# A change to a kernel

A Trainium2 kernel in raw Bass. Each change is traced through the code before it is run; then its result is given, and at the end why.

## The inputs

From the reference program:

~~~python
D_MODEL = 1024
BATCH = 1
SEQ = 256
DEPTH = 2
N_HEADS = 16
HEAD_DIM = D_MODEL // N_HEADS
N_KV_GROUPS = 4
HEADS_PER_GROUP = N_HEADS // N_KV_GROUPS
N_BRANCH = 3
CMP_LEN = 32
CMP_STRIDE = 16
CMP_HIDDEN = 4 * HEAD_DIM
SLC_LEN = 64
SLC_TOP_N = 16
WINDOW = 512
Q_BLOCK = 64
D_FF = 2816
CONV_WIDTH = 3
RMS_EPS = 1e-6
NEG_INF = -1e30
FORCE_SCORE = 1e30
GRID_W = 64
CTX_LEN = 256
N_MIXERS = 3
Q_BLOCK_2 = 128
ROPE_BASE = 10000.0
NORM_EPS = 1e-6
DIFF_DH = 64
DIFF_HEADS = D_MODEL // (2 * DIFF_DH)
GQA_DH = 128
GQA_HEADS = D_MODEL // GQA_DH
GQA_KV_HEADS = max(GQA_HEADS // 4, 1)
GQA_GROUP = GQA_HEADS // GQA_KV_HEADS
GLA_HEADS = 4
GLA_DK = D_MODEL // 2
GLA_DV = D_MODEL
GLA_DK_H = GLA_DK // GLA_HEADS
GLA_DV_H = GLA_DV // GLA_HEADS
GLA_GATE_RANK = 16
GLA_TAU = 16.0
GLA_CHUNK = 64
FFN_HIDDEN = ((8 * D_MODEL // 3 + 255) // 256) * 256
N_A = len(range(0, DEPTH, N_MIXERS))
N_B = len(range(1, DEPTH, N_MIXERS))
N_C = len(range(2, DEPTH, N_MIXERS))
def setup_inputs(seed=0):
    out = dict(first_inputs(seed))
    for name, value in second_inputs(seed + 1).items():
        if name != "x":
            out[name + "_2"] = value
    return out
def setup_inputs(seed=0):
    import zlib
    import numpy as np
    out = dict(_drawn_inputs(seed))
    spreads = {}
    factors = {'ada_b': 2.814,
     'kv_norm_g': 3.07,
     'kv_ada_b': 8.0,
     'cmp_pos': 3.199,
     'ada_b_2': 5.0,
     'norm1_g_2': 8.0,
     'norm2_g_2': 8.0,
     'diff_q_norm_2': 8.0,
     'diff_k_norm_2': 8.0,
     'diff_lambda_q1_2': 64.0,
     'diff_lambda_k1_2': 64.0,
     'diff_lambda_q2_2': 8.0,
     'diff_lambda_k2_2': 8.0,
     'diff_subln_2': 8.0,
     'gqa_q_norm_2': 8.0,
     'gqa_k_norm_2': 8.0}
    for name, (base, spread) in spreads.items():
        noise = np.random.default_rng([zlib.crc32(name.encode()), seed]).standard_normal(out[name].shape)
        drawn = base * np.exp(spread * noise) if base else spread * noise
        out[name] = jnp.asarray(drawn.astype(out[name].dtype))
    for name, factor in factors.items():
        out[name] = (out[name] * factor).astype(out[name].dtype)
    return out
~~~

## The kernel

This version passes the check below. Parts that the changes do not touch are left out, as marked.

~~~python
from contextlib import ExitStack, contextmanager
import concourse.bass as bass
import numpy as np
from concourse import mybir
F32 = mybir.dt.float32
F32R = mybir.dt.float32r
ALU = mybir.AluOpType
ACT = mybir.ActivationFunctionType
AX_X = mybir.AxisListType.X
P = 128
D = 1024
KC = D // P
# ... lines 13 to 24 left out
CMP_LEN, CMP_STRIDE = 32, 16
N_CMP = (SEQ - CMP_LEN) // CMP_STRIDE + 1
NB = GROUPS * N_CMP
MASKED = -1e30
GELU_SCALE = (2.0 / np.pi) ** 0.5
GRID_W = 64
LAMBDA_INIT = 0.2
# ... lines 32 to 38 stand in the diff
        self.marks = {}
        self.now = {}
    def done(self, ins, sem, label=None, by=1):
        ins.then_inc(sem, by)
# ... lines 43 to 48 left out
def trace(nc, t, io, out, stop):
    ctx = ExitStack()
    with ctx:
# ... lines 52 to 68 left out
        cols = sb("cols", [P, 512])
# ... lines 70 to 78 left out
        bank_all = ctx.enter_context(nc.psum_tensor("bank", [P, 8, 512], F32))
        bank = [bank_all[:, i, :] for i in range(8)]
# ... lines 81 to 85 left out
        lo_done = sem("lo_done")
# ... lines 87 to 89 left out
        ada_sum = sem("ada_sum")
        ada_col = sem("ada_col")
# ... lines 92 to 109 left out
        col_at = {}
# ... lines 111 to 131 left out
        def rv(v):
            return v if v < CMP_AT else v + 1
        def made_by_dve(m):
            return [v for s in subs if s["dv"] for v in range(s["v"], s["v"] + s["nvec"]) if rv(v) < m]
# ... lines 136 to 143 left out
        def acc_base(v):
            return 8 * len(made_by_dve(rv(v)))
        def mv(s, j):
            return VECS.index(s["v0"] + j)
        def bias_col(p):
            v = VECS[p]
            if v < 9:
                return col_at["ada_b"] + v * KC
            if v < 11:
                return col_at["kv_ada_b"] + (v - 9) * KC
            if v < 20:
                return col_at["ada_b"] + (v - 2) * KC
            return col_at["ada_b_2"] + (v - 20) * KC
        def ada_src(p):
            v = VECS[p]
            if v < 9:
                return io["ada_w"][0], v
            if v < 11:
                return io["kv_ada_w"], v - 9
            if v < 20:
                return io["ada_w"][1], v - 11
            return io["ada_w_2"][(v - 20) // 6], (v - 20) % 6
        def norm_col(layer, sub, which):
            return col_at["norm_g"] + ((layer * 3 + sub) * 2 + which) * KC
        plan = [("prologue",)]
        N = dict(unit=0, vec=2, chunk=0, bstep=0, silu=0, step=[0, 0, 0])
        def add(kind, w_in, w_out, T, nvec, v0, g_pre, g_post, weight, steps, parts, bsteps, Td=None):
            hb, slots = (2048, 0) if len(subs) in (4, 5, 6) else (0, 0 if (Td or T) == 512 else 2048)
            s = dict(n=len(subs), kind=kind, Td=Td or T, hb=hb, slots=slots, A=1 if len(subs) == 4 else 0, xb=0 if T == 256 and len(subs) not in (3, 4) else 4, cs=(1, 0) if kind == "diff" else (0, 1),
                     ks=[3, 4, 5, 6, 7, 0, 1, 2] if kind == "diff" else list(range(KC)), w_in=w_in, w_out=w_out, T=T, v=N["vec"], nvec=nvec, v0=v0, dv=len(subs) in (0, 2, 4, 6), u=N["unit"], c=N["chunk"],
                     b=N["bstep"], sc=N["silu"], sb=list(N["step"]), g_pre=g_pre, g_post=g_post, weight=weight,
                     post=g_post is not None, units=steps * parts, bsteps=bsteps)
            N["unit"] += steps * parts + bsteps
            N["vec"] += nvec
            N["chunk"] += 2 * steps if kind in ("ffn", "conv") else 0
            N["bstep"] += bsteps
            if kind == "ffn":
                N["silu"] += 2 * steps
            for q in range(parts if kind in ("ffn", "conv") else 0):
                N["step"][q] += steps
            subs.append(s)
        subs = []
        half, one = 0.5, 1.0
        add("ffn", io["ffn_w_in"][0, 0], io["ffn_w_out"][0, 0], 256, 5, 0, norm_col(0, 0, 0), norm_col(0, 0, 1), half, 11, 2, 11)
        add("conv", io["a_w_in"][0], io["a_w_out"][0], 256, 2, 3, norm_col(0, 1, 0), norm_col(0, 1, 1), one, 4, 3, 4)
# ... lines 189 to 198 stand in the diff
        def x_mark(si, tt):
            prev = si - 1
            while prev >= 0 and (not subs[prev]["bsteps"] or tt >= subs[prev]["Td"] // P):
                prev -= 1
            return None if prev < 0 else (f"s{prev}", "x", tt, 1)
        n_units = subs[-1]["u"] + subs[-1]["units"] + subs[-1]["bsteps"]
# ... lines 205 to 208 left out
        def for_b(eng, s, f):
            if s["bsteps"] == FC // 2 and not s["dv"]:
# ... lines 211 to 217 left out
            else:
                for j in range(s["bsteps"]):
                    f(j, None)
# ... lines 221 to 227 stand in the diff
        nsa_slots = []
        for J in range(len(nsa_jobs) + 7):
            if 0 <= J - 2 < len(nsa_jobs):
                nsa_slots += [("t", J - 2, kt) for kt in range((nsa_jobs[J - 2][3] + P - 1) // P)]
# ... lines 232 to 238 stand in the diff
            return 2.0 ** (-8.0 * (g * R + r + 1) / HEADS)
        flat_gate = gate_b[:, :, :].rearrange("p c d -> p (c d)")
        flat_diag = diag[:, :, :].rearrange("p h d -> p (h d)")
        flat_ada = ada[:, :, :].rearrange("p s n -> p (s n)")
        flat_astat = astat[:, :, :, :].rearrange("p b k r -> p (b k r)")
        class Wide:
            def __init__(w, s):
# ... lines 246 to 248 left out
                w.rope = io["rope64"] if w.diff else io["rope128"]
# ... lines 250 to 283 left out
        def gate_bank(s, h):
            return bank[h if s["kind"] in ("nsa", "gqa") else 4 + h if s["kind"] == "conv" else 6 + h]
# ... lines 286 to 317 left out
        def h_at(buf, s, k, tt, n=1):
# ... lines 319 to 363 left out
        def _(sp):
            def load_unit(u, src, k, i=None, per=0, n=None):
                s = u % RING
                if u >= RING or i is not None:
                    sp.wait_ge(lo_done, u - RING + 1 + (0 if i is None else i * per))
                dst = stage[:, s, 0:k * (n or UNIT // k)].rearrange("p (k n) -> p k n", k=k)
                sp.dma_start(dst, src).then_inc(w_landed[s], 16)
            def load_vec(v, src, j, half, i=None):
                for q in (2 * half, 2 * half + 1):
# ... lines 373 to 376 left out
                    if n >= ADA_RING or i is not None:
                        back = ring_free(n - ADA_RING + (0 if i is None else VEC_UNITS))
                        per = 8 if back[0] is acc_s else VEC_UNITS
                        sp.wait_ge(back[0], back[1] if i is None else back[1] - per + i * per)
                    c0 = j * D if i is None else i * D + j * D
                    a = src[q * 2 * P:(q + 1) * 2 * P, bass.ds(c0, D)].rearrange("(k p) n -> p k n", p=P)
                    sp.dma_start(ada[:, s, :].rearrange("p (k n) -> p k n", k=2), a).then_inc(ada_landed[s], 16)
            def col_unit(w, c0):
                return w[:, bass.ds(c0, WCOL)].rearrange("(k p) n -> p k n", p=P)
            def row_unit(w, r0):
                return w[bass.ds(r0, 2 * P), :].rearrange("(k p) n -> p k n", p=P)
# ... lines 388 to 398 left out
            sp.dma_start(xs[:, 0:2, :], io["x"][0].rearrange("(t p) d -> p t d", p=P)).then_inc(x_landed, 16)
            load_vec(0, *ada_src(0), 0)
            for k in range(RING):
                load_unit(k, subs[0]["w_in"][:, k % 2 * FF + k // 2 * WCOL:k % 2 * FF + (k // 2 + 1) * WCOL].rearrange("(k p) n -> p k n", p=P), KC)
            load_vec(0, *ada_src(0), 1)
            load_vec(1, *ada_src(1), 0)
            load_vec(1, *ada_src(1), 1)
            def load_cmp(kv):
                for q in range(2):
                    n = CMP_AT * VEC_UNITS + 2 * kv + q
                    sp.wait_ge(*ring_free(n - ADA_RING))
                    src = io["cmp_w1"][kv][q * D:(q + 1) * D, :].rearrange("(c p) h -> p c h", p=P)
                    sp.dma_start(ada[:, n % ADA_RING, :].rearrange("p (c h) -> p c h", c=KC), src).then_inc(ada_landed[n % ADA_RING], 16)
            cmp_late = []
            def load_tables(s):
                w = Wide(s)
                prev = subs[s["n"] - 1]
                sp.wait_ge(pe_s, t.at((f"s{prev['n']}", "gate", prev["Td"] // 256 - 1, 1)))
# ... lines 417 to 419 left out
                for k in range(2):
                    src = io[w.norms[k]][0].partition_broadcast(P).unsqueeze(1).broadcast_to([P, w.hh, w.dh])
                    sp.dma_start(flat_diag[:, 512 + k * 256:768 + k * 256].rearrange("p (h d) -> p h d", d=w.dh),
                                 src).then_inc(tables_landed, 16)
                if w.diff:
                    for k, name in enumerate(("q1", "k1", "q2", "k2")):
                        sp.dma_start(lam_in[:, k, :], io[f"diff_lambda_{name}_2"][0].partition_broadcast(P)).then_inc(lam_landed, 16)
            def b_units(s, u):
                def one_unit(j, i):
                    r0 = j * 2 * P if i is None else i * (RING * 2 * P) + j * 2 * P
                    load_unit(u + j, row_unit(s["w_out"], r0), 2, i, RING)
                    if s["dv"] and s["nvec"] == 5 and j == 1:
                        load_vec(s["v"] + 3, *ada_src(s["v"] + 3), 1)
                    if s["dv"] and s["nvec"] == 5 and j in (6, 10):
                        load_vec(s["v"] + 4, *ada_src(s["v"] + 4), j // 10)
                for_b(sp, s, one_unit)
# ... lines 436 to 442 stand in the diff
                            c1 = FF + k * WCOL if i is None else i * (3 * WCOL) + (FF + k * WCOL)
                            if i is not None or u + 2 * k >= RING:
                                load_unit(u + 2 * k, col_unit(s["w_in"], c0), KC, i, 6)
                            if i is not None or u + 2 * k + 1 >= RING:
                                load_unit(u + 2 * k + 1, col_unit(s["w_in"], c1), KC, i, 6)
# ... lines 448 to 453 stand in the diff
                        load_unit(u + 2 * k, col_unit(s["w_in"], k * WCOL), KC)
                        load_unit(u + 2 * k + 1, col_unit(s["w_in"], FF + k * WCOL), KC)
                        if s["nvec"] == 5 and k == 9:
                            load_vec(s["v"] + 3, *ada_src(s["v"] + 3), 0)
                    b_units(s, u + 22)
                elif s["kind"] == "conv":
                    sp.dma_start(w2[:, :, :], io["cmp_w2"].rearrange("k (h p) d -> p (k h) d", p=P)).then_inc(late_landed, 16)
                    sp.dma_start(xs[:, 2:4, :], io["ctx_2"][0].rearrange("(t p) d -> p t d", p=P)).then_inc(late_landed, 16)
                    halves = {2: (0, 0), 3: (0, 1), 6: (1, 0), 9: (1, 1)}
                    for n in range(12):
                        load_unit(u, col_unit(s["w_in"], (1, 2, 0)[n % 3] * D + n // 3 * WCOL), KC)
                        u += 1
                        if n in halves:
                            vi, half = halves[n]
                            load_vec(s["v"] + vi, *ada_src(s["v"] + vi), half)
                    b_units(s, u)
                elif s["kind"] in ("kv", "nsa", "diff", "gqa"):
                    if s["kind"] in ("diff", "gqa"):
                        load_tables(s)
                    for k in range(s["units"]):
                        if s["kind"] == "nsa" and k == 4:
# ... lines 475 to 482 left out
                    if s["kind"] == "nsa":
                        for k in range(s["nvec"]):
                            for half in range(2):
                                load_vec(s["v"] + k, *ada_src(s["v"] + k), half)
            for tt in range(2):
                sp.wait_ge(dve_s, t.at(x_mark(len(subs), tt)))
# ... lines 489 to 491 left out
        def _(pool):
# ... lines 493 to 537 left out
            def nsa_pool(tag):
                for i, (g_, tt, br, nk) in enumerate(nsa_jobs):
# ... lines 540 to 543 left out
                    if br == 0:
                        pool.wait_ge(pool_s, t.at((tag, "add", c - 1)))
                    t.done(g.tensor_tensor(o_sum[k % 2], o_sum[k % 2], o_add[c % 2], ALU.add), pool_s, (tag, "add", c))
# ... lines 547 to 558 left out
        def _(act):
            a = nc.scalar
            def split(n, i=None, per=0):
                if i is None and n >= n_units:
                    return
                s = n % RING
                k = 0 if i is None else i * per
                act.wait_ge(w_landed[s], 16 * (n // RING + 1) + (0 if i is None else i * (16 * per // RING)))
                if n >= RING or i is not None:
                    act.wait_ge(w_used, n - RING + 1 + k)
                a.copy(w_hi[:, s, :], stage[:, s, :]).then_inc(hi_done, 1)
            def mid_split(s, j, i=None, first=False):
                T = s["Td"]
# ... lines 572 to 590 left out
                a.copy(h_hi[:, o + slot * 2 * T:o + (slot + 1) * 2 * T], mid[:, bass.ds(c, 2 * T)]).then_inc(mhi_done, 1)
# ... lines 592 to 682 left out
            def gate(s, tag, c):
                for h in range(2):
                    act.wait_ge(pe_s, t.at((tag, "gate", c, h)))
                    t.done(a.copy(gate_b[:, c, h * 512:(h + 1) * 512], gate_bank(s, h)[:, :]), act_s, (tag, "gateb", c, h))
# ... lines 687 to 747 left out
            def wide_act(s, tag):
# ... lines 749 to 752 left out
                for n in range(s["units"] + 1):
# ... lines 754 to 778 left out
                    if 0 <= i < w.nk:
                        act.wait_ge(pe_s, t.at((tag, "ut", i)))
                        for c in range(2):
                            k = w.tiles(i) * P
                            if w.diff and i == 0 and c == 0:
                                act.wait_ge(*ring_free(rv(s["v"] - 1) * VEC_UNITS + 3))
# ... lines 785 to 847 left out
            act.wait_ge(dve_s, t.at("cols"))
# ... lines 849 to 853 left out
            for si, s in enumerate(subs):
# ... lines 855 to 860 left out
                T = s["T"]
                if s["kind"] == "ffn":
                    def step(j, i=None):
                        per = 6
# ... lines 865 to 897 left out
                def turn_over(j, i):
                    if i is not None or j + 1 < s["bsteps"]:
                        mid_split(s, j + 1, i)
                    if i is not None or j + AHEAD < s["bsteps"]:
                        split(s["u"] + s["units"] + j + AHEAD, i, RING)
                    if j == 0 and i is None and s["kind"] in ("nsa", "gqa"):
                        gate(s, tag, 0)
                    if j == 1 and i is None and early_half(nxt):
                        first_half(s, nxt)
                nxt = subs[si + 1] if si + 1 < len(subs) else None
                table(ACT.Sqrt)
                for_b(act, s, turn_over)
            boundary(subs[-1], None)
        @block.vector
        def _(dve):
            v = nc.vector
            def split(n, i=None, per=0):
                if i is None and n >= n_units:
                    return
                s = n % RING
                dve.wait_ge(hi_done, n + 1 + (0 if i is None else i * per))
                v.tensor_tensor(w_lo[:, s, :], stage[:, s, :], w_hi[:, s, :].bitcast(F32), ALU.subtract).then_inc(lo_done, 1)
            def mid_split(s, j, i=None):
                T = s["Td"]
# ... lines 922 to 926 left out
                v.tensor_tensor(h_lo[:, r], mid[:, bass.ds(c, 2 * T)], h_hi[:, r].bitcast(F32), ALU.subtract).then_inc(mlo_done, 1)
            def vec_row(vi, i=None, z=4):
                dve.wait_ge(ada_used, ring_free(rv(vi) * VEC_UNITS + 3)[1] + (0 if i is None else i * VEC_UNITS))
                v.tensor_copy(ada_row[:, :], bank[z][:, :]).then_inc(ada_rowed, 1)
            def vec_col(vi, i=None, z=5, o=0):
                dve.wait_ge(ada_sum, rv(vi) + 1 + (0 if i is None else i))
                src = bank[z][:, o:o + 16].rearrange("p (c s h) -> p s h c", c=4, s=2)
                for st in range(2):
                    if i is None:
                        dst, b = modv[:, vi, 8 * st:8 * st + 8], cols[:, bias_col(vi):bias_col(vi) + 8]
                    else:
                        flat = modv[:, :, :].rearrange("p v c -> p (v c)")
                        dst = flat[:, bass.ds(i * 16 + (vi * 16 + 8 * st), 8)]
                        b = cols[:, bass.ds(i * 8 + bias_col(vi), 8)]
                    ins = v.tensor_tensor(dst.rearrange("p (h c) -> p h c", h=2), src[:, st], b.rearrange("p (h c) -> p h c", h=2), ALU.add)
                ins.then_inc(ada_col, 1)
            def acc_ops(vi, ks, i=None):
                b = 0 if VECS[vi] < 20 else 1
                for kk in ks:
                    q, k = kk // 2, kk % 2
                    n = rv(vi) * VEC_UNITS + q
# ... lines 948 to 950 left out
                    if kk == 0:
                        dve.wait_ge(ada_sum, rv(vi) + (0 if i is None else i))
                        ins = v.tensor_scalar(acc, w, cond[:, b, kk, 0:1], None, ALU.mult)
                    else:
                        dve.wait_ge(acc_s, acc_base(vi) + kk + (0 if i is None else i * 8))
                        ins = v.scalar_tensor_tensor(out=acc, in0=w, scalar=cond[:, b, kk, 0:1], in1=acc, op0=ALU.mult, op1=ALU.add)
                    ins.then_inc(acc_s, 1)
            def acc_col(vi, z, i=None):
                dve.wait_ge(ada_sum, rv(vi) + (1 if i is None else i))
                src = bank[z][:, 0:32].rearrange("p (c j) -> p c j", j=4)[:, :, 0]
                if i is None:
# ... lines 962 to 968 stand in the diff
                for st in range(s["T"] // 256):
                    g = cols[:, s["g_pre"]:s["g_pre"] + 8]
                    t.done(v.scalar_tensor_tensor(out=modc[:, s["A"], 8 * st:8 * st + 8], in0=modv[:, mv(s, 1), 8 * st:8 * st + 8],
                                                  scalar=1.0, in1=g, op0=ALU.add, op1=ALU.mult), dve_s, (tag, "A", st))
            def mean(kind, tt, src, mark):
                dve.wait_ge(act_s, t.at(src))
                t.done(v.tensor_scalar(st(kind, tt, 2), st(kind, tt, 0), 1.0 / D, EPS, ALU.mult, ALU.add), dve_s, mark)
            def inverse(kind, tt, src, mark):
                dve.wait_ge(act_s, t.at(src))
                t.done(v.reciprocal(st(kind, tt, 4), st(kind, tt, 3)), dve_s, mark)
                dve.wait_ge(dve_s, t.at(mark))
            def y_update(s, tt):
# ... lines 981 to 995 left out
                for h in range(2):
                    x = xs[:, tt, h * 512:(h + 1) * 512]
                    dve.wait_ge(dve_s, t.at((tag, "upd", tt, h)))
                    if s["post"]:
                        t.done(v.scalar_tensor_tensor(out=x, in0=upd(h), scalar=st(0, tt, 4), in1=x, op0=ALU.mult, op1=ALU.add),
                               dve_s, (tag, "x", tt, h))
                    else:
                        t.done(v.tensor_tensor(x, upd(h), x, ALU.add), dve_s, (tag, "x", tt, h))
# ... lines 1004 to 1012 left out
            def affine(s, k, tt, src_tag):
                tag = f"s{s['n']}"
                dve.wait_ge(pe_s, t.at((src_tag, "tr", tt, k // 4)))
                if s["A"]:
                    if tt:
                        dve.wait_ge(pool_s, t.at((tag, "lo", group_of(s, k, 0), 0)))
                    else:
                        dve.wait_ge(pool_s, t.at((src_tag, "lo", group_of(subs[s["n"] - 1], k, 0), 0)))
                        dve.wait_ge(pool_s, t.at((src_tag, "lo", group_of(subs[s["n"] - 1], k, 1), 1)))
                t.done(v.tensor_scalar(h32(s, k, tt), xt(s, tt, k), modc[:, s["A"], k:k + 1], modv[:, mv(s, 0), k:k + 1], ALU.mult, ALU.add),
# ... lines 1023 to 1037 left out
            def boundary(prev, s):
# ... lines 1039 to 1045 left out
                one = [lambda k=k, tt=tt: affine(s, k, tt, tag) for tt in range(2) for k in range(KC)]
# ... lines 1047 to 1065 left out
            def gate(s, tag, st):
                if st == 0:
                    dve.wait_ge(ada_col, rv(mv(s, 2)) + 1)
                gv = modv[:, mv(s, 2), 8 * st:8 * st + 8]
                if s["post"]:
                    t.done(v.scalar_tensor_tensor(out=modc[:, 2, 8 * st:8 * st + 8], in0=gv, scalar=s["weight"],
                                                  in1=cols[:, s["g_post"]:s["g_post"] + 8], op0=ALU.mult, op1=ALU.mult), dve_s, (tag, "G", st))
                    gv = modc[:, 2, 8 * st:8 * st + 8]
                    dve.wait_ge(dve_s, t.at((tag, "G", st)))
                for h in range(2):
                    if st:
                        dve.wait_ge(pe_s, t.at((tag, "gate", st - 1, h)))
                    for k in range(4):
                        ins = v.tensor_scalar(diag[:, h, k * P:(k + 1) * P], ident[:, :], gv[:, 4 * h + k:4 * h + k + 1], None, ALU.mult)
                    t.done(ins, dve_s, (tag, "diag", st, h))
            def kv_dve(s, tag):
# ... lines 1082 to 1095 left out
                for kv in range(2):
                    for c in range(16):
                        dve.wait_ge(dve_s, t.at((tag, "ev", kv, 1)))
                        src = kc2[:, kv, :, 2 * c:2 * c + CMP_STRIDE * (N_CMP - 1) + 1:CMP_STRIDE]
# ... lines 1100 to 1113 left out
                v.scalar_tensor_tensor(out=gT, in0=hx2, scalar=1.0, in1=hx, op0=ALU.add, op1=ALU.mult).then_inc(ada_col, 1)
            def nsa_dve(s, tag):
# ... lines 1116 to 1128 left out
                for J in range(len(jobs) + 8):
                    if 0 <= J - 4 < len(jobs):
# ... lines 1131 to 1140 left out
                        else:
                            dst = o_add[c % 2]
                            if c >= 2:
                                dve.wait_ge(pool_s, t.at((tag, "add", c - 2)))
# ... lines 1145 to 1194 left out
            def wide_dve(s, tag):
# ... lines 1196 to 1198 left out
                dve.wait_ge(tables_landed, 64 if w.diff or subs[0]["kind"] == "gqa" else 128)
# ... lines 1200 to 1263 left out
            def diff_dve(s, tag, w):
# ... lines 1265 to 1268 left out
                for J in range(len(jobs) + 1):
# ... lines 1270 to 1278 left out
                    if 0 <= J - 1:
# ... lines 1280 to 1288 left out
                        t.done(v.scalar_tensor_tensor(out=p0, in0=p1, scalar=astat[:, b, 4, 0:1], in1=p0, op0=ALU.mult, op1=ALU.add), dve_s, (tag, "p", i))
                    if J >= 8 and J % 4 == 0:
                        osum((J - 8) // 4)
                gate(s, tag, 0)
                osum(7)
                dve.wait_ge(dve_s, t.at((tag, "osum", 7)))
                t.done(v.tensor_scalar(ada_row[:, 32:64], ada_row[:, 0:32], 1.0 / P, EPS, ALU.mult, ALU.add), dve_s, (tag, "omean"))
# ... lines 1296 to 1302 left out
                gate(s, tag, 1)
# ... lines 1304 to 1326 left out
            t.done(v.tensor_copy(cols[:, 0:ncol], bank[0][:, 0:ncol]), dve_s, "cols")
            for tt in range(2):
                x_norm(subs[0], tt)
            split(0)
            split(1)
            for vi in range(2):
                vec_row(vi)
                vec_col(vi)
            for si, s in enumerate(subs):
                tag = f"s{si}"
                if s["A"] == 0:
                    if not early_half(s):
                        mod_in(s, tag)
# ... lines 1340 to 1345 stand in the diff
                        split(u + 2 * j + 2, i, 6)
                        split(u + 2 * j + 3, i, 6)
                        if j == 10 and T == 512:
                            gate(s, tag, 1)
                        for q in range(2):
# ... lines 1351 to 1357 left out
                            v.tensor_tensor(mid[:, bass.ds(o, T)], silu_t[:, q, 0:T], bank[2 + q][:, 0:T], ALU.mult).then_inc(mid_done, 1)
                    def block3(j0, i):
                        for j in range(3):
                            step(j, i)
                            if s["dv"]:
                                if j == 0 and i is not None:
                                    acc_col(s["v"], 5, i)
# ... lines 1365 to 1368 left out
                        if has_vec(s, i) and not s["dv"]:
                            vec_col(s["v"], i)
                    for_steps(dve, s, block3)
                    for j in (9, 10):
                        if j == 10:
                            gate(s, tag, 0)
# ... lines 1375 to 1377 left out
                        if s["dv"] and j == 9:
                            acc_col(s["v"] + 2, 5)
                        if s["nvec"] == 5:
                            acc_ops(s["v"] + 3, range(0, 4) if j == 9 else range(4, 6))
                elif s["kind"] == "conv":
# ... lines 1383 to 1395 stand in the diff
                            k = 2 * j + q
                            cs, vp = silu_t[:, q, 0:256], conv_t[:, q, 0:258]
                            y1, y2 = silu_t[:, q, 256:512], silu_t[:, q, 0:256]
                            L = lambda x: (tag, x, k)
# ... lines 1400 to 1410 left out
                            w = lambda m: cols[:, w0 + m * KC + k:w0 + m * KC + k + 1]
                            t.done(v.tensor_scalar(y1, vp[:, 0:256], w(0), None, ALU.mult), dve_s, L("y0"))
                            dve.wait_ge(dve_s, t.at(L("y0")))
                            t.done(v.scalar_tensor_tensor(out=y2, in0=vp[:, 1:257], scalar=w(1), in1=y1, op0=ALU.mult, op1=ALU.add), dve_s, L("y1"))
                            dve.wait_ge(dve_s, t.at(L("y1")))
                            t.done(v.scalar_tensor_tensor(out=y1, in0=vp[:, 2:258], scalar=w(2), in1=y2, op0=ALU.mult, op1=ALU.add), dve_s, L("y2"))
                            dve.wait_ge(dve_s, t.at(L("y2")))
                            if q == 0:
                                dve.wait_ge(part_done[2], s["sb"][2] + j + 1)
                            else:
                                dve.wait_ge(w_used, u + 3 * j + 3)
# ... lines 1422 to 1427 stand in the diff
                elif s["kind"] == "nsa":
                    nsa_dve(s, tag)
                elif s["kind"] in ("diff", "gqa"):
                    wide_dve(s, tag)
                if s["kind"] not in ("ffn", "conv") or T == 512:
                    mid_split(s, 0)
                def turn_over(j, i):
                    if i is not None or j + 1 < s["bsteps"]:
                        mid_split(s, j + 1, i)
                    if i is not None or j + AHEAD < s["bsteps"]:
                        split(s["u"] + s["units"] + j + AHEAD, i, RING)
                    if j == 0 and i is None and s["kind"] in ("nsa", "gqa"):
                        gate(s, tag, 0)
                    if j == 1 and i is None and early_half(nxt):
                        first_half(nxt)
                    if s["nvec"] == 5:
                        if j < 2:
                            acc_ops(s["v"] + 3, (6 + j,))
                        if j == 3:
                            acc_col(s["v"] + 3, 2)
                        if j in last_acc:
                            acc_ops(s["v"] + 4, last_acc[j])
# ... lines 1450 to 1457 stand in the diff
            m = nc.tensor
            def vec_acc(vi, half, i=None, z0=4):
                b = 0 if VECS[vi] < 20 else 1
                for q in (2 * half, 2 * half + 1):
                    n = rv(vi) * VEC_UNITS + q
# ... lines 1463 to 1471 left out
            def vec_sum(vi, i=None, z=5, o=0):
                k = 0 if i is None else i
                if vi or i is not None:
                    pe.wait_ge(ada_col, rv(vi) + k)
                pe.wait_ge(ada_rowed, rowed(rv(vi)) + k)
                for c in range(4):
                    ins = m.matmul(bank[z][:, o + 4 * c:o + 4 * c + 4], ada_row[:, c * P:(c + 1) * P], sel[:, :], start=True, stop=True)
                ins.then_inc(ada_sum, 1)
            def acc_sum(vi, z, i=None):
                pe.wait_ge(acc_s, acc_base(vi) + (8 if i is None else i * 8))
                pe.wait_ge(ada_col, rv(vi) + (0 if i is None else i - 1))
                for c in range(KC):
                    ins = m.matmul(bank[z][:, 4 * c:4 * c + 4], acc[:, c * P:(c + 1) * P], ones[:, 0:4], start=True, stop=True)
                ins.then_inc(ada_sum, 1)
            def cols_product(s, dst, slot, q, first=False):
                T, ks = s["T"], s["ks"]
                if first and T == 512:
                    pe.wait_ge(dve_s, t.at((f"s{s['n']}", "h32", ks[3], s["cs"][1])))
                for k in ks:
                    if first:
# ... lines 1492 to 1506 left out
            def gate(s, tag, c):
                for h in range(2):
                    if c:
                        pe.wait_ge(act_s, t.at((tag, "gateb", c - 1, h)))
                    pe.wait_ge(dve_s, t.at((tag, "diag", c, h)))
                    t.done(m.matmul(gate_bank(s, h)[:, :], ones[:, :], diag[:, h, :], start=True, stop=True), pe_s, (tag, "gate", c, h))
            def down(s, tag, after, after_s):
                T = s["Td"]
                n_tiles = T // P
                nb = s["bsteps"]
                o = s["slots"]
                u = s["u"] + s["units"]
                pe.wait_ge(ada_col, rv(s["v"] + (2 if s["dv"] else s["nvec"] - 1)) + 1)
                if s["kind"] in ("ffn", "conv"):
                    pe.wait_ge(act_s, t.at((tag, "gateb", T // 256 - 1, 1)))
                if T == 512 and s["kind"] == "ffn":
# ... lines 1523 to 1527 left out
                def products(j, i, tt, kcs=(0, 1), halves=((0, 1),)):
                    slot, ms = (u + j) % RING, j % RING
                    for hs in halves:
                        for kc in kcs:
                            first = i is None and j == 0 and kc == 0
                            last = j == nb - 1 and kc == 1 and i is None
                            r = o + (2 * ms + kc) * T + tt * P
                            passes = ((h_hi, w_hi), (h_hi, w_lo), (h_lo, w_hi))
                            for n, (a_, w_) in enumerate(passes):
                                for h in hs:
                                    ins = m.matmul(y_bank(T, tt, h)[:, :], a_[:, r:r + P],
                                                   w_[:, slot, kc * D + h * 512:kc * D + (h + 1) * 512],
                                                   start=first and n == 0, stop=last and n == 2)
# ... lines 1541 to 1554 left out
                if s["kind"] in ("nsa", "gqa"):
                    gate(s, tag, 0)
# ... lines 1557 to 1559 left out
                if s["dv"]:
                    for j in range(2, nb - 2):
                        step(j, None)
                        if j == 2 and s["nvec"] == 5:
                            pe.wait_ge(mid_done, s["c"] + 2 * nb)
                            acc_sum(s["v"] + 3, 2)
                elif nb == FC // 2:
# ... lines 1567 to 1569 left out
                    step(nb - 3, None)
                for tt in range(n_tiles):
                    for j in range(nb - 2, nb):
                        if tt == 0:
                            ready(j)
# ... lines 1575 to 1582 stand in the diff
            def rows_product(s, tag, dst, slot, tt, width, first):
                T, ks = s["T"], s["ks"]
                if first and T == 512 and tt // 2 == s["cs"][0]:
                    pe.wait_ge(pool_s, t.at(lo_mark(s, ks[-1], tt // 2)))
                for k in ks:
                    if first:
# ... lines 1589 to 1592 left out
                    m.matmul(dst, h_hi[:, r], w_lo[:, slot, c], start=False, stop=False)
                    ins = m.matmul(dst, h_lo[:, r], w_hi[:, slot, c], start=False, stop=(k == ks[-1]))
                return ins
            def kv_pe(s, tag):
                u, T = s["u"], s["T"]
                for n in range(6):
                    pe.wait_ge(lo_done, u + n + 1)
                    for q in range(2):
                        if n >= 2 and not (n in (3, 5) and q):
                            eng, who = (dve_s, n - 2) if n < 4 else (act_s, n - 2)
                            if (n - 2) % 2 == 0 or n - 2 == 1 or q == 0:
                                pe.wait_ge(eng, t.at((tag, "ev", who, q)))
                        if n in (3, 5):
                            ins = rows_product(s, tag, bank[2 * (n % 2)][:, q * 256:(q + 1) * 256], (u + n) % RING, q, WCOL, False)
# ... lines 1607 to 1614 left out
                for q in range(VEC_UNITS):
# ... lines 1616 to 1619 left out
                    if q == 0 and s["n"] + 1 < len(subs):
                        pe.wait_ge(pool_s, t.at(lo_mark(subs[s["n"] + 1], KC - 1)))
# ... lines 1622 to 1628 left out
                pe.wait_ge(ada_col, CMP_AT + 1)
# ... lines 1630 to 1640 left out
            def nsa_pe(s, tag):
# ... lines 1642 to 1663 left out
                for J in range(len(jobs) + 7):
# ... lines 1665 to 1674 left out
                    if J in nsa_vec:
                        vi, half = s["v"] + nsa_vec[J][0], nsa_vec[J][1]
                        if not half and vi > s["v"]:
                            pe.wait_ge(ada_rowed, rowed(rv(vi - 1)))
# ... lines 1679 to 1708 left out
                    if J >= 6 and (J - 6) % 3 == 2:
                        k = (J - 6) // 3
                        n = nsa_slot["f", k, 0]
                        pe.wait_ge(pool_s, t.at((tag, "add", 2 * k + 1)))
# ... lines 1713 to 1717 left out
            def wide_pe(s, tag):
# ... lines 1719 to 1753 left out
                for J in range(len(jobs) + 3):
# ... lines 1755 to 1767 left out
                    if 0 <= J - 2 < len(jobs):
                        i = J - 2
                        h, tt, k0 = jobs[i]
                        src, dst = (probs_d[i % 2][0], bank[4 + i % 2]) if w.diff else (probs_g[i % 2], bank[2 + i % 2])
# ... lines 1772 to 1813 left out
            pe.wait_ge(dve_s, t.at("cols"))
            for tt in range(2):
                turn(subs[0], tt)
            for vi in range(2):
                vec_acc(vi, 0)
                vec_acc(vi, 1)
                vec_sum(vi)
            def fills(s):
                return s is not None and s["n"] > 0 and s["nvec"] > 0 and s["xb"] == 0 and s["kind"] != "nsa" and not s["dv"]
            for si, s in enumerate(subs):
                tag = f"s{si}"
                u, c, T = s["u"], s["c"], s["T"]
                def up_step(j, i, parts, banks, first, also=None):
                    k = 0 if i is None else i * 3
                    for part in range(parts):
                        n = u + parts * j + part
                        pe.wait_ge(lo_done, n + 1 + k * parts)
                        for q in range(2):
                            if s["kind"] == "ffn":
                                if part == 0 and (s["sc"] + 2 * j + q >= 2 or i is not None):
                                    pe.wait_ge(silu_done, s["sc"] + 2 * j + q - 1 + 2 * k)
                                if part == 1 and (c + 2 * j + q >= 2 or i is not None):
                                    pe.wait_ge(mid_done, c + 2 * j + q - 1 + 2 * k)
                            elif j:
                                if part < 2:
                                    pe.wait_ge(dve_s, t.at((tag, "v", 2 * (j - 1) + q)))
                                else:
                                    pe.wait_ge(mid_done, c + 2 * (j - 1) + q + 1)
                            ins = cols_product(s, bank[banks[part] + q], n % RING, q, first and part == 0 and q == 0)
                            ins.then_inc(w_used if q else part_done[part], 1)
                            if also:
                                for f in also.get((part, q), ()):
                                    f()
                if s["kind"] == "ffn":
                    def block3(j0, i):
                        for j in range(3):
                            first = i is None and j == 0
                            if j < 2 and has_vec(s, i) and not first and not s["dv"]:
                                vec_acc(s["v"], j, i)
                            also = None
                            if s["dv"] and j == 0 and i is not None:
                                also = {(0, 1): (lambda: acc_sum(s["v"], 5, i),)}
                            elif first and s["nvec"] and not fills(s) and not s["dv"]:
                                also = {(0, 0): (lambda: vec_acc(s["v"], 0),)}
                            up_step(j, i, 2, (0, 2), first, also)
                        if has_vec(s, i) and not s["dv"]:
                            vec_sum(s["v"], i)
                    for_steps(pe, s, block3)
                    also = {}
                    up_step(9, None, 2, (0, 2), False, {(0, 1): (lambda: acc_sum(s["v"] + 2, 5),)} if s["dv"] else None)
                    if T == 256:
                        also[1, 0] = (lambda: gate(s, tag, 0),)
                    else:
                        also[0, 1] = (lambda: gate(s, tag, 0),)
                        also[1, 0] = (lambda: gate(s, tag, 1),)
                    up_step(10, None, 2, (0, 2), False, also)
                elif s["kind"] == "conv":
                    v0, v1 = s["v"], s["v"] + 1
                    def early_gate():
                        pe.wait_ge(ada_col, rv(v1) + 1)
                        gate(s, tag, 0)
                    up_step(0, None, 3, (0, 2, 6), True)
                    vec_acc(v0, 1)
                    up_step(1, None, 3, (0, 2, 6), False, {(0, 1): (lambda: vec_sum(v0),)})
# ... lines 1878 to 1884 stand in the diff
                elif s["kind"] == "nsa":
                    nsa_pe(s, tag)
                elif s["kind"] in ("diff", "gqa"):
                    wide_pe(s, tag)
                nxt = subs[si + 1] if si + 1 < len(subs) else None
                n_tiles = s["Td"] // P
                def after(tt):
                    if nxt and n_tiles == 4 and tt >= 2:
                        turn(nxt, tt - 2)
# ... lines 1894 to 1899 stand in the diff
                        turn(nxt, n_tiles - 1)
    return t
NAMES = ["x", "c", "ada_w", "ada_b", "norm_g", "ffn_w_in", "ffn_w_out", "a_w_in", "a_conv", "a_w_out", "kv_norm_g",
         "kv_ada_w", "kv_ada_b", "kv_w", "cmp_pos", "cmp_w1", "cmp_w2", "b_w_in", "b_w_out", "c_2", "ctx_2", "c_ctx_2",
         "ada_w_2", "ada_b_2", "norm1_g_2", "norm2_g_2", "ffn_w_gu_2", "ffn_w_down_2", "diff_w_in_2", "diff_w_out_2",
# ... lines 1905 to 1914 left out
def program(nc, shapes, marks):
    io = {n: nc.dram_tensor(f"in_{n}", shapes[n], F32, kind="ExternalInput").ap() for n in NAMES + ["rope64", "rope128"]}
    out = nc.dram_tensor("out_0", (1, SEQ, D), F32, kind="ExternalOutput").ap()
    return trace(nc, Tally(marks), io, out, STOP).marks
# ... lines 1919 to 1930 left out
~~~

## The check

Each version is built for the chip and then run in the instruction-level simulator with its race detector on. The run must end, and the outputs must be finite and agree with the reference within bounds. A version can fail by a data race, a semaphore race, a deadlock, NaN or inf, wrong values, a read of memory that it has not written, or a refusal by the build. The simulator fills memory that was never written with NaN and refuses most reads of bytes that still belong to an earlier tile. The race detector takes semaphore waits and drains, with what follows from them, as order. Queue order serves between TensorE's matmuls and transposes, except in the row-tile case below; on another engine it does not order a compute instruction's write after an earlier compute instruction's read, whatever the distance. It also counts as data races, when nothing orders them, two engines on one PSUM bank and 32-partition quadrant, reads included; two matmuls from different row tiles of one tiling mode into one bank and quadrant; and two Pool instructions in which different Q7 cores both read or both write the same 16 partitions, the cores being counted from each operand's start partition. A wait on an engine's compute instruction covers its earlier compute instructions. Most reads of SBUF or PSUM bytes last written under another tensor's name are refused, padding included.

## Change 1, to the kernel above

~~~diff
--- before.py
+++ after.py
@@ -32,7 +32,7 @@
 AHEAD = 2
 VEC_UNITS = 4
 CMP_AT = 14
-VECS = [*range(9), 11, 12, 13, 9, 10, *range(14, 27), 28, 29, 30, 27, 31]
+VECS = [*range(9), 11, 9, 10, 12, 13, *range(14, 25), 28, 29, 30, 25, 26, 27, 31]
 class Tally:
     def __init__(self, marks=None):
         self.known = marks
@@ -189,10 +189,10 @@
         add("ffn", io["ffn_w_in"][0, 1], io["ffn_w_out"][0, 1], 256, 5, 6, norm_col(0, 2, 0), norm_col(0, 2, 1), half, 11, 2, 11)
         add("kv", io["kv_w"], None, 256, 0, 9, col_at["kv_norm_g"], None, one, 6, 1, 0)
         add("ffn", io["ffn_w_in"][1, 0], io["ffn_w_out"][1, 0], 256, 5, 11, norm_col(1, 0, 0), norm_col(1, 0, 1), half, 11, 2, 11)
-        add("nsa", io["b_w_in"][0], io["b_w_out"][0], 256, 8, 14, norm_col(1, 1, 0), norm_col(1, 1, 1), one, 5, 1, 4)
+        add("nsa", io["b_w_in"][0], io["b_w_out"][0], 256, 6, 14, norm_col(1, 1, 0), norm_col(1, 1, 1), one, 5, 1, 4)
         add("ffn", io["ffn_w_in"][1, 1], io["ffn_w_out"][1, 1], 256, 3, 17, norm_col(1, 2, 0), norm_col(1, 2, 1), half, 11, 2, 11)
         add("diff", io["diff_w_in_2"][0], io["diff_w_out_2"][0], 512, 0, 20, col_at["norm1_g_2"], None, one, 12, 1, 4)
-        add("ffn", io["ffn_w_gu_2"][0], io["ffn_w_down_2"][0], 512, 1, 23, col_at["norm2_g_2"], None, one, 11, 2, 11)
+        add("ffn", io["ffn_w_gu_2"][0], io["ffn_w_down_2"][0], 512, 3, 23, col_at["norm2_g_2"], None, one, 11, 2, 11)
         add("gqa", io["gqa_w_in_2"][0], io["gqa_w_out_2"][0], 512, 0, 26, col_at["norm1_g_2"] + KC, None, one, 6, 1, 4, Td=256)
         add("ffn", io["ffn_w_gu_2"][1], io["ffn_w_down_2"][1], 256, 1, 29, col_at["norm2_g_2"] + KC, None, one, 11, 2, 11)
         subs = subs[:stop]
@@ -221,7 +221,9 @@
         def y_bank(T, tt, h):
             return bank[(4 + 2 * tt + h) % 8]
         def has_vec(s, i):
-            return s["dv"] or s["nvec"] == 5 or s["nvec"] == 1 and i is None
+            return s["dv"] or s["nvec"] == 3 or s["nvec"] == 1 and i is None
+        def pause_bank(nxt):
+            return 5 if nxt["xb"] == 0 else 2
         def unit_part(s, tag, n, q):
             return (w_used, s["u"] + n + 1) if q else (pe_s, t.at((tag, "pu", n)))
         nsa_jobs = [(g, tt, br, N_CMP if br == 0 else (tt + 1) * P) for g in range(GROUPS) for tt in range(2) for br in (1, 2, 0)]
@@ -232,7 +234,7 @@
             if J >= 6 and (J - 6) % 3 == 2:
                 nsa_slots.append(("f", (J - 6) // 3, 0))
         nsa_slot = {x: n for n, x in enumerate(nsa_slots)}
-        nsa_vec = {1 + 4 * n // 3: (n // 2, n % 2) for n in range(16)}
+        nsa_vec = {2 + 2 * n: (n // 2, n % 2) for n in range(12)}
         def last_slot(i):
             return nsa_slot["t", i, (nsa_jobs[i][3] + P - 1) // P - 1]
         def slope(g, r):
@@ -436,7 +438,8 @@
             for s in subs:
                 u = s["u"]
                 if s["kind"] == "ffn":
-                    src, j0 = ada_src(s["v"]) if s["nvec"] else (None, 0)
+                    first = ada_src(s["v"])
+                    later = ada_src(s["v"] + 1) if s["nvec"] > 1 else (None, 0)
                     def block3(k0, i):
                         for k in range(3):
                             c0 = k * WCOL if i is None else i * (3 * WCOL) + k * WCOL
@@ -448,6 +451,7 @@
                             if i is None and cmp_late:
                                 load_cmp(cmp_late.pop())
                             if k != (1 if s["dv"] else 2) and has_vec(s, i):
+                                src, j0 = first if i is None else (later[0], later[1] - 1)
                                 load_vec(s["v"], src, j0, min(k, 1), i)
                     for_steps(sp, s, block3)
                     for k in (9, 10):
@@ -962,7 +966,8 @@
                     dst, b = modv[:, vi, 0:8], cols[:, bias_col(vi):bias_col(vi) + 8]
                 else:
                     dst = modv[:, :, :].rearrange("p v c -> p (v c)")[:, bass.ds(i * 16 + (vi - 1) * 16, 8)]
-                    b = cols[:, bass.ds(i * 8 + (bias_col(vi) - 8), 8)]
+                    per = bias_col(vi + 1) - bias_col(vi)
+                    b = cols[:, bass.ds(i * per + (bias_col(vi) - per), 8)]
                 v.tensor_tensor(dst, src, b, ALU.add).then_inc(ada_col, 1)
             def mod_in(s, tag):
                 dve.wait_ge(ada_col, max(rv(mv(s, 0)), rv(mv(s, 1))) + 1)
@@ -1340,6 +1345,8 @@
                     if s["kind"] == "kv" and si + 1 < len(subs):
                         mod_in(subs[si + 1], f"s{si + 1}")
                     boundary(subs[si - 1] if si else None, s)
+                    if si and subs[si - 1]["nvec"] == 5:
+                        acc_col(subs[si - 1]["v"] + 4, pause_bank(s))
                 u, c, T = s["u"], s["c"], s["T"]
                 if s["kind"] == "ffn":
                     def step(j, i=None):
@@ -1383,13 +1390,13 @@
                     w0 = col_at["a_conv"]
                     for j in range(4):
                         split(u + 3 * j + 2)
-                        split(u + 3 * j + 3)
-                        split(u + 3 * j + 4)
                         if j == 1:
                             vec_col(s["v"])
                         if j == 3:
                             vec_col(s["v"] + 1)
-                            gate(s, tag, 0)
+                        split(u + 3 * j + 3)
+                        split(u + 3 * j + 4)
+                        if j == 3:
                             mid_split(s, 0)
                         for q in range(2):
                             n = c + 2 * j + q
@@ -1422,6 +1429,8 @@
                             v.tensor_tensor(mid[:, k * T:(k + 1) * T], y1, bank[6 + q][:, 0:256], ALU.mult).then_inc(mid_done, 1)
                         if j in (0, 2):
                             vec_row(s["v"] + j // 2)
+                        if j == 2:
+                            gate(s, tag, 0)
                 elif s["kind"] == "kv":
                     kv_dve(s, tag)
                     continue
@@ -1450,8 +1459,6 @@
                 nxt = subs[si + 1] if si + 1 < len(subs) else None
                 last_acc = {4: (0, 1), 5: (2,), 6: (3,), 8: (4, 5), 9: (6, 7)}
                 for_b(dve, s, turn_over)
-                if s["dv"] and s["nvec"] == 5:
-                    acc_col(s["v"] + 4, 2)
             boundary(subs[-1], None)
         @block.tensor
         def _(pe):
@@ -1575,8 +1582,6 @@
                         if j == nb - 1:
                             after(tt)
                         last = tt == n_tiles - 1 and j == nb - 1
-                        if tt == 0 and j == nb - 1 and s["dv"] and s["nvec"] == 5:
-                            acc_sum(s["v"] + 4, 2)
                         ins = products(j, None, tt, (0, 1), ((0,), (1,)) if last else ((0, 1),))
                         if tt == n_tiles - 1:
                             ins.then_inc(w_used, 1)
@@ -1878,7 +1883,7 @@
                     vec_acc(v1, 0)
                     up_step(2, None, 3, (0, 2, 6), False)
                     vec_acc(v1, 1)
-                    up_step(3, None, 3, (0, 2, 6), False, {(0, 1): (lambda: vec_sum(v1),), (1, 1): (early_gate,)})
+                    up_step(3, None, 3, (0, 2, 6), False, {(0, 0): (lambda: vec_sum(v1),), (2, 0): (early_gate,)})
                 elif s["kind"] == "kv":
                     kv_pe(s, tag)
                     continue
@@ -1894,6 +1899,8 @@
                 down(s, tag, after, nxt)
                 if nxt:
                     turn(nxt, n_tiles - 2)
+                    if s["nvec"] == 5:
+                        acc_sum(s["v"] + 4, pause_bank(nxt))
                     if fills(nxt):
                         vec_acc(nxt["v"], 0)
                     if not early_half(nxt):
~~~

### Trace

**Step 1. Inventory.**
- `VECS` is reordered: 9 and 10 move to positions 10, 11, and 25, 26, 27 move to 28..30.
- `add`: nsa `nvec` 8→6, sub 8 `nvec` 1→3.
- `has_vec` tests 3 instead of 5. `pause_bank` is new and gives bank 5 or 2.
- `nsa_vec` has 12 entries, J = 2, 4, ..., 24.
- SP: `first`/`later` choose the source of the modulation loads into the `ada` ring.
- `acc_col`: the bias stride becomes `per`.
- DVE: `acc_col(v+4)` moves from the end of the down phase to after `boundary`, with a new bank.
- DVE conv: splits, `vec_col` and `gate` are reordered.
- PE: `acc_sum(v+4, 2)` leaves `down`; a new one comes after `turn(nxt, n_tiles - 2)`.
- PE conv: `vec_sum(v1)` moves to (0,0) and the gate to (2,0).

**Step 2. Do positions and counts agree?** Positions per sub: sub 0 2..6, conv 7, 8, sub 2 9..13, sub 4 14..18, nsa 19..24, sub 6 25..27, sub 8 28..30, sub 10 31. That fills 32 entries. Values made by DVE with one column set are 28, 29, 30 among those ≥20. Those are gqa's gate (Td=256) and two of the last ffn, so one stream is enough. Values 20..27, which the 512-column subs need, come from nsa and sub 8 through `vec_col`, which writes both `st`. The counts agree.

**Step 3. Does the loop load the right columns?** The indexing `i*8` with `(vi - 1)` and `k = i*3` shows i = 1, 2 in the rolled trips. Sub 2: the static trip loads value 11; `later` is `(kv_ada_w, 0)`, j0 = -1, so c0 = D - D = 0, then D: values 9 and 10. Sub 6: 28, then j0 = 2 gives columns 3 and 4: values 29 and 30. Sub 8: value 25, then j0 = -1 gives columns 0 and 1 of `ada_w_2[1]`: values 26 and 27. All match `VECS`.

**Step 4. Biases.** `acc_col` at i=1 reads `bias_col(vi)`, at i=2 `bias_col(vi)+per = bias_col(vi+1)`. In sub 2 the second is `kv_ada_b`'s first column. The sign of `per` depends on `col_at`, filled in lines left out. For sub 8, `vec_col` uses `i*8 + bias_col(28)`, i.e. values 25, 26, 27 in `ada_b_2`. These are right.

**Step 5. Sub 8's rolled vectors.** PE runs `vec_acc(v, j, i)` into bank 4, then `vec_sum` into bank 5. Could the next `vec_acc` overwrite bank 4 before DVE read it? `vec_sum` waits `ada_rowed` first, on the same queue, so no. Could `vec_sum` overwrite bank 5? It waits `ada_col, rv(vi)+k`, i.e. the previous column has been read. `up_step` uses banks 0..3 and the gate 6, 7. `down` waits `ada_col` for position 30. Nothing collides.

**Step 6. Conv order.** PE step 3 needs units u+9, u+10, u+11; DVE splits u+9 and u+10 at j=2 and u+11 first at j=3. `vec_sum(v1)` after (0,0) needs `vec_row` (end of j=2), and `vec_col` follows before the later splits. `early_gate` waits `rv(v1)+1` before writing banks 4, 5; DVE has then read them. `diag` is written at the end of j=2 and needs position 5 (value 5), made in sub 0. No cycle.

**Step 7. Can the new pause deadlock?** PE `acc_sum(v+4)` waits for `acc_s` (the last `acc_ops` at j=9, before `boundary`) and `ada_col >= rv(vi)` (position v+3, at j=3). Neither needs `boundary`. kv's early `mod_in(subs[4])` waits for the larger of positions 9 and 12, so `ada_col >= 13`; position 13 is not needed yet. It runs on.

**Step 8. Bank 5 into conv.** Sub 0's y banks are 4..7; `turn(nxt, 0)` follows the tile-0 update of x, whose reads of bank 5 are then over, though `turn`'s own wait is left out. DVE reads bank 5 after `boundary`. The next writer of bank 5, `vec_sum(v0)`, waits `ada_col >= 7`, i.e. position 6's `acc_col` is complete. Ordered. For nsa the first writer of bank 5 is in left-out lines.

**Step 9. Bank 2 into kv.** kv has n=3, so `xb`=4 and `pause_bank` returns 2. PE writes bank 2 in `acc_sum(13, 2)`; before that it waits `ada_col >= 13`, so the earlier column is read. DVE's read is now `acc_col(13, 2)`, placed after `boundary(subs[2], s)`.

Who writes bank 2 next? `kv_pe`: products alternate, the printed form being `bank[2 * (n % 2)]` for n=3, 5. The wait at n=3 on `("ev", 1, q)` shows that n=3 reuses n=1's bank. The transposed x of kv sits in banks 4..7 and is still needed by sub 4's `affine`. So n=1 writes bank 2 (its exact destination is in lines 1607-1614).

**Step 10. Is n=1 ordered after that read?** The printed wait at n=1 is `pe.wait_ge(lo_done, u + n + 1)`, i.e. u+2; the "ev" waits begin at n=2. `lo_done` comes from DVE splits. Do units u, u+1 get split before `acc_col`? `turn_over` stops at the sub's own last b unit, and conv and ffn start with split u+2, so units u and u+1 of the next sub belong to the hand-over, in `boundary`, whose body is left out. That is ahead of `acc_col` on DVE. A wait on these covers only earlier DVE instructions. n=0 waits for Pool's low parts, made from `affine` results that are produced inside `boundary`. The next printed `ada_col` wait on PE, `CMP_AT + 1`, comes after all six products.

So nothing printed makes the n=1 matmul follow DVE's read of `bank[2][:, 0:32]`.

**Step 11. Was it ordered before?** Formerly `acc_col(s["v"] + 4, 2)` stood before `boundary` on DVE, so kv's first waits covered it and no other wait was needed. The move removes that cover. The Trainium skill's PSUM page says VectorE reading and TensorE writing one bank and quadrant at once is a collision the hardware does not arbitrate. In time DVE probably reads first, but time is not order.

**Step 12. Weighing.** Conv and sub 8 hold. The bank-2 pair at kv, DVE `acc_col(13, 2)` against PE's product n=1, lacks an order in the printed lines, on every schedule. A hidden wait in lines 1607-1614 or a later split could supply it. `nsa_pe`'s bank 5 is a second, unseen candidate. A data race report on bank 2 is the expected first failure; values would probably come out right otherwise.

Verdict before the run: it fails with a data race (chance of passing: 27 in 100).

### Result

The version failed with a data race.

~~~text
PsumBankConflict: PSUM bank conflict (core 0): PE WRITE(bank) and the earlier DVE READ(bank) both use PSUM bank 2, partitions 0-31, and nothing orders them: the earlier instruction is DVE instruction #485 and engine PE is only synchronized with DVE instructions through #484.
Prior Instruction I-5562 : DVE TensorTensor wait:S[ada_sum]>=14 out=[dt.float32@modv_set+208:[[512, 128], [1, 8]]] in=[dt.float32@bank_set+1024:[[4096, 128], [4, 8]], dt.float32@cols_set+88:[[512, 128], [1, 8]]] op=AluOpType.add  update:S[ada_col]++1
Current Instruction I-12273 :  PE Matmult wait:S[lo_done]>=84 out=[dt.float32@bank_set+1024:[[4096, 128], [1, 256]]] in=[dt.float32r@h_hi_set:[[4096, 128], [1, 256]], dt.float32r@w_hi_set+4096:[[6144, 128], [1, 128]]] start_tensor_calc=True stop_tensor_calc=False tile_size=(128, 128) tile_position=(0, 0) 
~~~

## Trying a fix

Steps 9 to 11 found this fault. `modv_set+208` is 13 * 16, so I-5562 is `acc_col(13, 2)`; I-12273 waits `lo_done` 84, `u + n + 1` with u = 82 and n = 1. PE must wait for `ada_col` 14 there. Step 12's likely bank 5 case at nsa needs the same wait.

~~~diff
--- before.py
+++ after.py
@@ -1602,4 +1602,6 @@
                 u, T = s["u"], s["T"]
                 for n in range(6):
+                    if n == 1:
+                        pe.wait_ge(ada_col, rv(s["v"] - 1) + 1)
                     pe.wait_ge(lo_done, u + n + 1)
                     for q in range(2):
@@ -1889,4 +1891,5 @@
                     continue
                 elif s["kind"] == "nsa":
+                    pe.wait_ge(ada_col, rv(s["v"] - 1) + 1)
                     nsa_pe(s, tag)
                 elif s["kind"] in ("diff", "gqa"):
~~~

The counts are 14 at kv and 20 at nsa, each the increment of the paused `acc_col`. PE has issued `acc_sum` and the turns before either wait, and DVE reaches `acc_col` right after `boundary`, so a cycle is unlikely. The risk is a second fault in left-out lines: the bank or ring schedule of nsa with 12 vector halves, or sub 8's three vectors, none of which this run reached for certain. Chance of passing: 73 in 100.

The patched version passed the check.

The run confirms that no race is left in the simulator; the patched version was not run on a chip. The kv wait cures the fault: product n = 1 now follows the read. That nsa "needs the same wait" is a guess at left-out lines: no message shows a race there, so it may only add order. No other printed place needs mending.

## Why change 1 failed

The deciding rule, stated with the check, is that two engines on one PSUM bank and quadrant need an order, reads included. Before the change `acc_col` stood ahead of `boundary` on DVE, so PE's first waits of kv covered it. After the change the read is DVE instruction #485, and PE's waits before product n = 1 reach only #484.

A chip is exposed too: by the Trainium skill's PSUM page, such overlap is not arbitrated, raises `PSUM_COLLISION` and spoils reads. Whether these two overlap in time was not run.

The trace in hindsight. The forecast was right, by the real cause; steps 9 to 11 decided it and hold. One slip, without weight for the forecast, is in step 1: value 27 does not move, as it stood at position 30 before the change too; only 25 and 26 move, to 28 and 29.

Steps 9 and 10 rested on left-out lines for n = 1's destination, for the splits inside `boundary` and for what n = 0 waits on. The message confirms the destination and that no wait of PE reached the read. Step 4 left the sign of `per` open and step 8 the wait of `turn` before bank 5 is written at conv. The patched version keeps those lines unchanged and passes, so in the simulator neither is a fault. At nsa's bank 5, open in steps 8 and 12, it adds a wait, so its pass does not settle whether order was missing there.

To carry over. When a PSUM read moves behind a hand-over on its engine, find the next access to that bank and quadrant from another engine, reads included. Check that this access is ordered after the read: by a wait, its own or an earlier one on its engine, on an increment from the read or from a later compute instruction or drain of the read's engine, or by such a wait reached through a third engine. A wait on an instruction now ahead of the read does not cover it.
